# A change to a kernel

A Trainium2 kernel in raw Bass. Each change is traced through the code before it is run; then its result is given, and at the end why.

## The inputs

From the reference program:

~~~python
D_MODEL = 2048
BATCH = 1
SEQ = 256
DEPTH = 2
DEC_BATCH = 8
DEC_SEQ = 1
PAST_LEN = 2048
PAGE_SIZE = 128
N_EVEN = (DEPTH + 1) // 2
N_ODD = DEPTH // 2
EPS = 1e-6
NEG_INF = -1e30
A_HEADS = 16
A_KV_HEADS = 4
A_GROUP = A_HEADS // A_KV_HEADS
HEAD_DIM = 64
A_WIDTH = A_HEADS * HEAD_DIM
A_KV_WIDTH = A_KV_HEADS * HEAD_DIM
WINDOW = 128
SWA_BLOCK = 128
ROPE_THETA = 10000.0
CONV_DIM = D_MODEL // 2
CONV_W = 3
GLA_HEADS = 4
GLA_WIDTH = D_MODEL // 2
GLA_DV = GLA_WIDTH // GLA_HEADS
GLA_DK = GLA_DV // 2
GLA_K_WIDTH = GLA_HEADS * GLA_DK
GLA_RANK = 16
GLA_TAU = 16.0
GLA_CHUNK = 64
POOL_DIM = D_MODEL // 2
POOL_WINDOWS = (2, 4, 8, 16)
POOL_GROUPS = 4
POOL_GDIM = POOL_DIM // POOL_GROUPS
POOL_BUF = 15
D_FF = -(-8 * D_MODEL // (3 * 256)) * 256
EVEN_IN = A_WIDTH + 2 * A_KV_WIDTH + 3 * CONV_DIM
EVEN_OUT = A_WIDTH + CONV_DIM
ODD_IN = 2 * GLA_K_WIDTH + 2 * GLA_WIDTH + GLA_RANK + POOL_DIM
ODD_OUT = GLA_WIDTH + POOL_DIM
~~~

The reference program's inputs, by name, type and shape:

~~~text
x_prompt: float32 [1, 256, 2048]
x_sample: float32 [8, 1, 2048]
cache_swa_k: float32 [1, 8, 128, 4, 64]
cache_swa_v: float32 [1, 8, 128, 4, 64]
state_conv: float32 [1, 8, 2, 1024]
state_gla: float32 [1, 8, 4, 128, 256]
state_pool: float32 [1, 8, 15, 1024]
norm_mix: float32 [2, 2048]
norm_ffn: float32 [2, 2048]
w_in_even: float32 [1, 2048, 4608]
w_out_even: float32 [1, 2048, 2048]
q_norm: float32 [1, 64]
k_norm: float32 [1, 64]
attn_sinks: float32 [1, 16]
conv_w: float32 [1, 3, 1024]
w_in_odd: float32 [1, 2048, 4112]
w_out_odd: float32 [1, 2048, 2048]
w_alpha_up: float32 [1, 16, 512]
b_alpha: float32 [1, 512]
gla_out_norm: float32 [1, 256]
w_pool: float32 [1, 4, 256, 256]
pool_scale: float32 [1, 1024]
w_gate: float32 [2, 2048, 5632]
w_up: float32 [2, 2048, 5632]
w_down: float32 [2, 5632, 2048]
~~~

## The kernel

This version passes the check below. Parts that the changes do not touch are left out, as marked.

~~~python
from contextlib import ExitStack
import numpy as np
import concourse.bass as bass
from concourse import mybir
F32 = mybir.dt.float32
F32R = mybir.dt.float32r
BF16 = mybir.dt.bfloat16
I32 = mybir.dt.int32
ALU = mybir.AluOpType
ACT = mybir.ActivationFunctionType
AX = mybir.AxisListType.X
P = 128
D = 2048
TP, NB = 256, 8
T = TP + NB
KC = D // P
FF = 5632
FC = FF // P
HD, NH, NKV, GRP = 64, 16, 4, 4
PAST = 2048
EPS = 1e-6
GH, GDK, GDV = 4, 128, 256
# ... lines 23 to 28 left out
AHEAD = 3
IN_UNITS = KC // 2
EVEN_GROUPS = 9
ATT = 31
U_EVEN = 0
U_OUT_E = U_EVEN + EVEN_GROUPS * IN_UNITS
U_FFN0 = U_OUT_E + 4 * IN_UNITS
GU_ITERS = FF // COLS
DN_UNITS = FC // 2
U_DN0 = U_FFN0 + GU_ITERS * 2 * IN_UNITS
U_ODD = U_DN0 + 4 * DN_UNITS
U_OUT_O = U_ODD + 8 * IN_UNITS + 2
# ... lines 41 to 43 left out
G_EVEN = 4
G_OUT_E = G_EVEN + EVEN_GROUPS
G_FFN0 = G_OUT_E + 4
G_DN0 = G_FFN0 + 2 * GU_ITERS
G_ODD = G_DN0 + 4
G_OUT_O = G_ODD + 9
G_FFN1 = G_OUT_O + 4
G_DN1 = G_FFN1 + 2 * GU_ITERS
V_MIX, V_FFN, V_CONV, V_PSC, V_BAL, V_GLA, V_Q, V_K = 0, 32, 64, 88, 96, 100, 102, 103
# ... lines 53 to 91 left out
    return np.ascontiguousarray(np.concatenate(rows, axis=0).T)
def decoder_step(nc, a, o):
# ... lines 94 to 97 left out
    with ctx:
# ... lines 99 to 101 left out
        def put(name, shape, at, dt=F32):
# ... lines 103 to 119 left out
        acc4, sq4 = sqs[:, 0, :, :], sqs[:, 1, :, :]
# ... lines 121 to 196 left out
        ps = ctx.enter_context(nc.psum_tensor("ps", [P, 8, 512], F32))
# ... lines 198 to 202 left out
        units_done = sem("units_done")
        tile_done = sem("tile_done")
        evac_t = sem("evac_t")
        evac_g = sem("evac_g")
# ... lines 207 to 209 left out
        sq_done = sem("sq_done")
        acc_sum = sem("acc_sum")
        acc_done = sem("acc_done")
# ... lines 213 to 230 left out
        dv = sem("dv")
# ... lines 232 to 243 left out
        sc_done = sem("sc_done")
# ... lines 245 to 324 left out
        y_ok = sem("y_ok")
        d_y = sem("d_y")
        def at_turn(eng, i, step, first):
            if i is None:
                return first
            return i * step + first if isinstance(i, int) else eng.snap(i * step + first)
# ... lines 331 to 338 left out
        def split_hi(act, n, i=None, step=0, up=None):
            if beyond(n, i, step):
                return
            landed = at_turn(act, i, 16 * step // RING, 16 * (n // RING + 1))
            if up is not None:
                up = at_turn(act, i, up[1], up[0])
            free = at_turn(act, i, step, n - RING + 1)
# ... lines 346 to 348 left out
            if n >= RING:
                act.wait_ge(units_done, free)
# ... lines 351 to 353 left out
        def split_lo(dve, n, i=None, step=0):
            if beyond(n, i, step):
                return
            dve.wait_ge(hi_done, at_turn(dve, i, step, n + 1))
            for dst, src, hi in zip(pieces(wlo, n, True), pieces(raw, n), pieces(whi, n, True)):
                ins = dve.tensor_tensor(dst, src, hi.bitcast(F32), ALU.subtract)
            ins.then_inc(lo_done, 1)
        block = ctx.enter_context(nc.Block())
        @block.sync
        def _(sp):
            def load(n, w, row, col, i=None, step=0, up=None):
                p = P if up is None else HD
                src = [w[r:r + 2 * p, :].rearrange("(k p) n -> p k n", p=p)[:, :, bass.ds(col, COLS)] for r in (row, up or row)]
                if n >= RING:
                    sp.wait_ge(lo_done, at_turn(sp, i, step, n - RING + 1))
# ... lines 369 to 380 left out
            with sp.Fori(0, 2, 1) as i:
                for g, base in enumerate((2560, 3584, 1536)):
                    col = sp.snap(i * COLS + base)
                    for j in range(IN_UNITS):
                        load(n0 + IN_UNITS * g + j, w_even, 2 * P * j, col, i=i, step=3 * IN_UNITS)
            with sp.Fori(0, 2, 1) as i:
                for h in range(2):
                    col = i * (2 * COLS) + COLS * h
                    for j in range(IN_UNITS):
                        n = U_OUT_E + IN_UNITS * h + j
                        if j not in ATTN_UNITS:
                            load(n, w_out_e, 2 * P * OUT_E_ORDER[j], col, i=i, step=2 * IN_UNITS)
# ... lines 393 to 395 left out
                        load(n, w_out_e, lower, col if lower else (i * 2 + h) * COLS, i=i, step=2 * IN_UNITS, up=lower + 4 * HD)
            def ffn(layer, n_gu, n_dn):
                with sp.Fori(0, GU_ITERS, 1) as i:
                    col = sp.snap(i * COLS)
                    for h, w in enumerate((a["w_gate"][layer], a["w_up"][layer])):
                        for j in range(IN_UNITS):
                            load(n_gu + IN_UNITS * h + j, w, 2 * P * j, col, i=i, step=2 * IN_UNITS)
                with sp.Fori(0, 2, 1) as i:
                    for h in range(2):
                        col = i * (2 * COLS) + COLS * h
                        for j in range(DN_UNITS):
                            load(n_dn + DN_UNITS * h + j, a["w_down"][layer], 2 * P * j, col, i=i, step=2 * DN_UNITS)
            ffn(0, U_FFN0, U_DN0)
            n = U_ODD
            for base in ODD_COLS:
                if base is None:
# ... lines 412 to 417 left out
                else:
                    for j in range(IN_UNITS):
                        load(n, w_odd, 2 * P * j, base)
                        n += 1
            assert n == U_OUT_O
            with sp.Fori(0, 2, 1) as i:
                for h in range(2):
                    col = i * (2 * COLS) + COLS * h
                    for j in range(IN_UNITS):
                        row = 2 * P * OUT_O_ORDER[j]
                        load(U_OUT_O + IN_UNITS * h + j, w_out_o, row, col if row else (i * 2 + h) * COLS, i=i, step=2 * IN_UNITS)
            ffn(1, U_FFN1, U_DN1)
        @block.tensor
        def _(pe):
            def unit(n, yhi, ylo, k0, bank, first, last, i=None, step=0, taken=None, single=False):
                pe.wait_ge(lo_done, at_turn(pe, i, step, n + 1))
                s = n % RING
                for t in range(4):
                    if taken is not None and t < 3:
                        pe.wait_ge(evac_t, taken[0] + t)
                    if taken is not None and t == 3:
                        pe.wait_ge(evac_g, taken[1])
# ... lines 440 to 446 left out
                mm.then_inc(units_done, 1)
            def norm_sum(m):
                if m == 0:
                    pe.wait_ge(acc_done, 3)
                    chunks = 4
                else:
                    pe.wait_ge(acc_sum, m)
                    chunks = 1
                for t in range(chunks):
                    mm = pe.matmul(ps[:, 4, 0:T], ones[:, :], acc4[:, t, :], start=t == 0, stop=t == chunks - 1)
                mm.then_inc(ss_done, 1)
            def input_T(g):
                pe.wait_ge(d_x[g], 16)
                if g:
                    pe.wait_ge(evac_g, g)
# ... lines 462 to 486 left out
            def qk_sum(q, n):
# ... lines 488 to 494 left out
                for t in range(n):
                    mm = pe.matmul(ps[:, 4 + t, 0:T], blk, sq4[:, t, :], start=True, stop=True)
                mm.then_inc(qss, 1)
            def qk_rot(q, c0, n):
                pe.wait_ge(qnorm, q + 1)
                for t in range(n):
                    mm = pe.matmul(ps[:, 4 + t, 0:T], rot, qk[:, c0 + t, :], start=True, stop=True)
# ... lines 502 to 585 left out
            for u in range(EVEN_GROUPS * IN_UNITS):
# ... lines 587 to 595 left out
                if u == 5:
                    pe.wait_ge(evac_g, 4)
# ... lines 598 to 602 left out
                for q, (c0, n) in enumerate(((0, 4), (4, 4), (8, 2))):
                    if u == IN_UNITS * q + 8:
                        qk_sum(q, n)
                    if u == IN_UNITS * q + 13:
                        qk_rot(q, c0, n)
                if u == 30:
                    kv_T()
                i, at = divmod(u - ATT, 4)
                if at == 0 and 1 <= i <= 8:
                    attend(i - 1)
                if at == 0 and 0 <= i < 8:
                    scores(i)
                if at == 3 and 0 <= i < 8:
# ... lines 616 to 629 left out
            def out_proj(U, G, order, tiles, even):
                with pe.Fori(0, 2, 1) as i:
                    for h in range(2):
                        for j in range(IN_UNITS):
                            if j == 0:
                                pe.wait_ge(evac_g, at_turn(pe, i, 2, G - 1) if h == 0 else at_turn(pe, i, 2, G))
                            if h == 1 and j == 0:
                                if even:
                                    pe.wait_ge(ct_ok, 2)
                                else:
                                    pe.wait_ge(ostd, 1)
                            if even and h == 0 and j in (0, 2):
                                pe.wait_ge(conv_l, 1 + j // 2)
                            if even and h == 0 and j == 3:
                                pe.wait_ge(o_done, 9)
                            if not even and h == 0 and j in (0, 2):
                                pe.wait_ge(pml, 4 + 2 * j)
                            if not even and h == 0 and j in (4, 6):
                                pe.wait_ge(ocl, j // 2 - 1)
                            taken = None
                            if h == 0 and j == 0:
                                taken = (tiles - 2, at_turn(pe, i, 1, G))
                            unit(U + IN_UNITS * h + j, yh, yl, 2 * order[j], 4 * h, j == 0, j == IN_UNITS - 1,
                                 i=i, step=2 * IN_UNITS, taken=taken)
            def ffn(layer, U, G, m):
                def gate_up(i, peeled):
                    for h in range(2):
                        for j in range(IN_UNITS):
                            if j == 0:
                                pe.wait_ge(evac_g, at_turn(pe, i, 2, G - 1 + h))
                            if peeled and h == 0:
                                pe.wait_ge(xl_done, 4 * m + j // 2 + 1)
                            if peeled and h == 1 and j == 0:
                                pe.wait_ge(rstd_done, m + 1)
                            unit(U + IN_UNITS * h + j, xh, xl, 2 * j, 4 * h, j == 0, j == IN_UNITS - 1,
                                 i=i, step=2 * IN_UNITS)
                            if peeled and h == 0 and j == 5:
                                pe.wait_ge(evac_g, G)
                                norm_sum(m)
                gate_up(None, True)
                with pe.Fori(1, GU_ITERS, 1) as i:
                    gate_up(i, False)
                U2, G2 = U + 2 * IN_UNITS * GU_ITERS, G + 2 * GU_ITERS
                hid = GU_ITERS * (layer + 1)
                with pe.Fori(0, 2, 1) as i:
                    for h in range(2):
                        for j in range(DN_UNITS):
                            if j == 0:
                                pe.wait_ge(evac_g, at_turn(pe, i, 2, G2 - 1 + h))
# ... lines 679 to 682 left out
                            if layer == 1 and j == 0:
                                pe.wait_ge(y_ok, at_turn(pe, i, 2, 2))
                            unit(U2 + DN_UNITS * h + j, hh, hl, 2 * j, 4 * h, j == 0, j == DN_UNITS - 1,
                                 i=i, step=2 * DN_UNITS)
                            if layer == 1 and (h, j) in ((1, 2), (1, DN_UNITS - 1)):
                                k = 0 if j == 2 else 1
                                stage = (gbuf, ubuf)[k]
                                pe.wait_ge(evac_g, at_turn(pe, i, 2, G2 + k + 1))
# ... lines 691 to 696 left out
            out_proj(U_OUT_E, G_OUT_E, OUT_E_ORDER, 3 * EVEN_GROUPS, True)
            ffn(0, U_FFN0, G_FFN0, 1)
            def gate_rank():
                pe.wait_ge(evac_g, G_ODD + 2)
# ... lines 701 to 704 left out
            def att():
                pe.wait_ge(kd_ok, 1)
                pe.wait_ge(zb_ok, 1)
                for h in range(GH):
                    for n in range(NCH):
                        r = CH * (n % 2)
                        q = 2 * h + n // 2
                        mm = pe.matmul(ps[r:r + CH, 4, q * CH:(q + 1) * CH], sq4[:, h, n * CH:(n + 1) * CH],
# ... lines 713 to 722 left out
            def v_T(half):
                pe.wait_ge(evac_g, G_ODD + 4 + half)
# ... lines 725 to 744 left out
            def gla_out(h):
# ... lines 746 to 751 left out
                for e in range(2):
                    for n in range(NCH):
                        r, q = CH * (n % 2), n // 2
                        out = ps[:, 4 if n % 2 == 0 else 7, e * P + q * CH:e * P + (q + 1) * CH]
                        c0 = h * GDV + e * P
                        mm = pe.matmul(out, vtok[r:r + CH, q, c0:c0 + P], attS[r:r + CH, 2 * h + q, :],
# ... lines 758 to 797 left out
            def pool_T(half, part):
                pe.wait_ge(evac_g, G_ODD + 6 + half)
# ... lines 800 to 820 left out
            def out_sum():
# ... lines 822 to 824 left out
                for h in range(GH):
                    for e in range(2):
                        q = 2 * (h % 2) + e
                        mm = pe.matmul(ps[:, 4 + h, 0:T], ones[:, :], (sq4 if h < 2 else acc4)[:, q, :], start=e == 0, stop=e == 1)
                mm.then_inc(oss, 1)
            tiles_before = 3 * EVEN_GROUPS
            for q, (col, s0) in enumerate(zip(ODD_COLS, ODD_FIRST)):
                G = G_ODD + q
                units = IN_UNITS if col is not None else 2
                for j in range(units):
                    s = s0 + j
                    n = U_ODD + s
                    if col is None:
# ... lines 838 to 844 left out
                        mm.then_inc(units_done, 1)
                    else:
                        if q == 0:
                            pe.wait_ge(xl_done, 8 + j // 2 + 1)
                        if q == 0 and j == 0:
                            pe.wait_ge(evac_g, G - 1)
                        if q == 2 and j == 0:
                            pe.wait_ge(evac_g, G)
                        unit(n, xh, xl, 2 * j, 0, j == 0, j == IN_UNITS - 1, single=True,
                             taken=(tiles_before - 2, G) if q > 2 and j == 0 else None)
                    if s == 5:
                        pe.wait_ge(evac_g, G_ODD)
# ... lines 857 to 890 left out
            out_proj(U_OUT_O, G_OUT_O, OUT_O_ORDER, tiles_before, False)
            ffn(1, U_FFN1, G_FFN1, 3)
        @block.scalar
        def _(act):
            steps = [0]
            def own(ins):
                steps[0] += 1
                ins.then_inc(ac, 1)
                act.wait_ge(ac, steps[0])
# ... lines 900 to 903 left out
            def norm_prep(m, g, G, base, i=None):
                taken = at_turn(act, i, 2, G + 1)
                added = 3 * m + max(g - 1, 0) if i is None else at_turn(act, i, 1 + g, 3 * m)
                c0 = 4 * g
                act.wait_ge(evac_g, taken)
                if i is not None or g > 1:
                    act.wait_ge(acc_done, added)
                c = c0 if i is None else act.snap(i * 8 + c0)
                for t in range(4):
                    ins = act.activation(xh[:, c0 + t, :] if i is None else xh[:, bass.ds(c + t, 1), :],
                                         x[:, c0 + t, :] if i is None else x[:, bass.ds(c + t, 1), :], ACT.Copy,
                                         scale=vec[:, base + c0 + t:base + c0 + t + 1] if i is None
                                         else vec[:, bass.ds(c + base + t, 1)])
                ins.then_inc(xh_done, 1)
                slot = slice(min(g, 1), min(g, 1) + 1) if i is None or g else bass.ds(i, 1)
                act.activation(sqs[:, slot, :, :].rearrange("p o c t -> p (o c t)"),
                               (x[:, c0:c0 + 4, :] if i is None else x[:, bass.ds(c, 4), :]).rearrange("p c t -> p (c t)"),
                               ACT.Square).then_inc(sq_done, 1)
            def inverse_root(r, v, sums, count):
                own(act.activation(r, sums, ACT.Ln, scale=1.0 / count, bias=eps[:, :]))
                act.activation(r, r, ACT.Exp, scale=-0.5)
                return act.activation(v, sums, ACT.Identity, scale=1.0 / count, bias=eps[:, :])
            def root(m):
                act.wait_ge(ss_done, m + 1)
                inverse_root(seed[:, :], acc4[:, 0, :], ps[:, 4, 0:T], D).then_inc(std_done, 1)
            split_hi(act, 0)
            act.wait_ge(d_vec, 16)
            norm_prep(0, 0, 0, V_MIX)
            split_hi(act, 1)
            norm_prep(0, 1, 1, V_MIX)
# ... lines 934 to 974 left out
            for u in range(EVEN_GROUPS * IN_UNITS):
                n = U_EVEN + u + AHEAD
                split_hi(act, n)
                if u == 0:
                    norm_prep(0, 2, 2, V_MIX)
# ... lines 980 to 983 left out
                if u == 2:
                    norm_prep(0, 3, 3, V_MIX)
# ... lines 986 to 995 left out
                if u in (10, 11, 12, 13):
                    r, p = divmod(u - 10, 2)
                    src = a["attn_sinks"][0, 8 * p + 4 * r:8 * p + 4 * r + 4].unsqueeze(1).unsqueeze(2)
                    at = HD * r + 32 * p
                    act.dma_start(sink_col[at:at + 32, :], src.broadcast_to([4, NB, 1])).then_inc(d_sink, 16)
# ... lines 1001 to 1008 left out
                for q, (c0, nq) in enumerate(((0, 4), (4, 4), (8, 2))):
                    if u == IN_UNITS * q + 7:
                        act.wait_ge(evac_g, G_EVEN + q + 1)
                        if q:
                            act.wait_ge(qnorm, q)
                        act.activation(sq4[:, 0:nq, :], qk[:, c0:c0 + nq, :], ACT.Square).then_inc(qsq, 1)
                    if u == IN_UNITS * q + 9:
                        act.wait_ge(qss, q + 1)
                        inverse_root(ubuf[:, 0:nq, :], sq4[:, 0:nq, :], ps[:, 4:4 + nq, 0:T], HD).then_inc(qstd, 1)
# ... lines 1018 to 1033 left out
                i, at = divmod(u - ATT, 4)
                if at == 0 and 1 <= i <= 8:
                    out_hi(i - 1)
                if at == 0 and 0 <= i < 8:
                    exps(i)
                if at == 3 and 0 <= i < 8:
# ... lines 1040 to 1058 left out
            def out_proj(U, G, m, base, split_rows):
                with act.Fori(0, 2, 1) as i:
                    for h in range(2):
                        for j in range(IN_UNITS):
                            n = U + IN_UNITS * h + j + AHEAD
                            up = (16 * (h + 1), 32) if split_rows and (j + AHEAD) in ATTN_UNITS else None
                            split_hi(act, n, i=i, step=2 * IN_UNITS, up=up)
                        norm_prep(m, h, G + h, base, i=i)
            def ffn(layer, U, G, m):
                def gate_up(i, peeled):
                    for k in range(2 * IN_UNITS):
                        split_hi(act, U + k + AHEAD, i=i, step=2 * IN_UNITS)
                        if peeled and k == 5:
                            root(m)
                        if k == IN_UNITS - 1:
                            act.wait_ge(evac_g, at_turn(act, i, 2, G + 1))
                            act.activation(gbuf[:, :, :], gbuf[:, :, :], ACT.Silu).then_inc(silu_done, 1)
                    act.wait_ge(h_ready, at_turn(act, i, 1, 11 * layer + 1))
                    dst = hh[:, 0:4, :] if i is None else hh[:, bass.ds(act.snap(i * 4), 4), :]
                    act.activation(dst, ubuf[:, :, :], ACT.Copy).then_inc(hh_done, 1)
                gate_up(None, True)
                with act.Fori(1, GU_ITERS, 1) as i:
                    gate_up(i, False)
                U2, G2 = U + 2 * IN_UNITS * GU_ITERS, G + 2 * GU_ITERS
                if layer == 0:
                    with act.Fori(0, 2, 1) as i:
                        for h in range(2):
                            for j in range(DN_UNITS):
                                split_hi(act, U2 + DN_UNITS * h + j + AHEAD, i=i, step=2 * DN_UNITS)
                            norm_prep(2, h, G2 + h, V_MIX + KC, i=i)
                    return
                def rows_out(i, k):
                    col = at_turn(act, i, 2 * COLS, COLS * k)
# ... lines 1092 to 1094 left out
                    act.activation(sq4[:, :, :].rearrange("p a t -> p (a t)")[:, 0:2 * COLS], psf[:, 2048 * k:2048 * k + 2 * COLS], ACT.Copy)
                    act.activation(acc4[0:NB, :, :].rearrange("p a t -> p (a t)")[:, 0:COLS], ps[0:NB, 4 * k + 2, :], ACT.Copy).then_inc(y_ok, 1)
                    act.wait_ge(y_ok, 2 * i + k + 3)
                    act.dma_start(y_prompt[0].rearrange("(q p) d -> p q d", q=2)[:, :, bass.ds(col, COLS)],
                                  sq4[:, :, :].rearrange("p a t -> p (a t)")[:, 0:2 * COLS].rearrange("p (q d) -> p q d", q=2)
                                  ).then_inc(d_y, 16)
                    act.dma_start(y_sample.rearrange("b s d -> (b s) d")[:, bass.ds(col, COLS)],
                                  acc4[0:NB, :, :].rearrange("p a t -> p (a t)")[:, 0:COLS]).then_inc(d_y, 16)
                for i in range(2):
                    for k in range(2 * DN_UNITS):
                        split_hi(act, U2 + k + AHEAD, i=i, step=2 * DN_UNITS)
                        if k == DN_UNITS + 2:
                            rows_out(i, 0)
                    rows_out(i, 1)
            out_proj(U_OUT_E, G_OUT_E, 1, V_FFN, True)
# ... lines 1110 to 1112 left out
            act.wait_ge(evac_g, G_ODD)
            act.wait_ge(units_done, U_ODD)
# ... lines 1115 to 1144 left out
            for s in range(U_OUT_O - U_ODD):
                split_hi(act, U_ODD + s + AHEAD)
                if s == 5:
                    root(2)
                if s == 11:
                    act.wait_ge(zb_ok, 1)
                    own(act.activation(sq4[:, :, :], acc4[:, :, :], ACT.Abs))
                if s == 12:
                    own(act.activation(sq4[:, :, :], sq4[:, :, :], ACT.Exp, scale=-1.0))
                    act.activation(sq4[:, :, :], sq4[:, :, :], ACT.Ln, bias=ones[:, 0:1]).then_inc(ln_ok, 1)
                if s == 15:
                    act.wait_ge(b_ok, 1)
                    act.activation(acc4[:, :, :], gbuf[:, :, :], ACT.Exp, scale=1.0 / 16)
                    act.activation(sq4[:, :, :], gbuf[:, :, :], ACT.Exp, scale=-1.0 / 16).then_inc(eb_ok, 1)
# ... lines 1159 to 1198 left out
                for half in range(2):
# ... lines 1200 to 1216 left out
                    if s == 57 + 8 * half:
                        act.wait_ge(evac_g, G_ODD + 8 + half)
# ... lines 1219 to 1222 left out
                if s == 56:
                    act.wait_ge(so_ps, 16)
                    own(act.activation(oF[:, :, TP:T], ps[:, 7, 0:64].rearrange("p (c b) -> p c b", c=8), ACT.Copy))
                if s == 57:
                    act.wait_ge(kd_ok, 1)
                    act.activation(sq4, oF[:, 0:4, :], ACT.Square)
                    act.activation(acc4, oF[:, 4:8, :], ACT.Square).then_inc(osq, 1)
# ... lines 1230 to 1232 left out
            out_proj(U_OUT_O, G_OUT_O, 3, V_FFN + KC, False)
# ... lines 1234 to 1252 left out
        def _(dve):
            steps = [0]
            def own(ins):
                steps[0] += 1
                ins.then_inc(dv, 1)
                dve.wait_ge(dv, steps[0])
            def norm_rest(r, c0, base, i=None):
                dve.wait_ge(xh_done, at_turn(dve, i, 2, r + 1))
                c = c0 if i is None else dve.snap(i * 8 + c0)
                for t in range(4):
                    at = slice(c0 + t, c0 + t + 1) if i is None else bass.ds(c + t, 1)
# ... lines 1264 to 1269 stand in the diff
                return dve.scalar_tensor_tensor(out, scratch, 1.5, r, ALU.add, ALU.mult)
            def norm_factor(m):
                dve.wait_ge(std_done, m + 1)
                refine(seed[:, :], acc4[:, 0, :], acc4[:, 1, :], rstd[:, :]).then_inc(rstd_done, 1)
                dve.wait_ge(rstd_done, m + 1)
            def take(G, dst, scale, tiles=4, done=None):
                for t in range(tiles):
                    if t == 3:
                        dve.wait_ge(units_done, done)
                    else:
                        dve.wait_ge(tile_done, take.tiles + t + 1)
                    ins = dve.tensor_tensor(dst(t), ps[:, t, 0:T], scale, ALU.mult)
                    ins.then_inc(evac_g if t == tiles - 1 else evac_t, 1)
# ... lines 1283 to 1285 left out
            def take_input(g):
                dve.wait_ge(head_done, g + 1)
                dve.tensor_copy(x[:, 4 * g:4 * g + 4, :], ps[:, 4:8, 0:T]).then_inc(evac_g, 1)
            take_input(0)
            split_lo(dve, 0)
            norm_rest(0, 0, V_MIX)
            take_input(1)
            split_lo(dve, 1)
            norm_rest(1, 4, V_MIX)
            split_lo(dve, 2)
# ... lines 1296 to 1298 left out
            def row_max(i):
# ... lines 1300 to 1302 left out
                own(dve.reduce_max(small[:, b:b + 4], psf[:, 4 * 512:4 * 512 + 4 * nk].rearrange("p (g k) -> p g k", g=4), AX))
                own(dve.scalar_tensor_tensor(small[:, b + 4:b + 8], small[:, b:b + 4], -HD ** -0.5,
                                             nsink_row[:, 4 * kv:4 * kv + 4], ALU.mult, ALU.min))
                dve.tensor_tensor(small[:, b + 8:b + 12], small[:, b + 4:b + 8], sink_row[:, 4 * kv:4 * kv + 4],
                                  ALU.add).then_inc(negm_done, 1)
            def normalise(i):
# ... lines 1309 to 1311 left out
                own(dve.tensor_tensor(small[:, b + 12:b + 16], small[:, b + 12:b + 16], small[:, b + 16:b + 20], ALU.add))
                own(dve.reciprocal(small[:, b + 20:b + 24], small[:, b + 12:b + 16]))
                dve.tensor_tensor(prob[:, i % 2, :, 0:nk], prob[:, i % 2, :, 0:nk],
                                  small[:, b + 20:b + 24].unsqueeze(2).broadcast_to([P, GRP, nk]), ALU.mult).then_inc(pn_done, 1)
            def out_lo(i):
                q, kv, p, r, nk = item(i)
                dve.wait_ge(oh_done, i + 1)
                at = (slice(r, r + HD), slice(4 * p, 4 * p + 4), slice(q * P, (q + 1) * P))
                dve.tensor_tensor(yl[at], ps[r:r + HD, 6, :].rearrange("p (g t) -> p g t", g=4), yh[at].bitcast(F32),
                                  ALU.subtract).then_inc(o_done, 1)
            def conv(h, j):
                for t in range(4):
                    w = vec[:, V_CONV + 8 * j + 4 * h + t:V_CONV + 8 * j + 4 * h + t + 1]
                    for dst, src in ((gbuf[:, t, 0:TP], conv_in[:, t, j:j + TP]),
                                     (gbuf[:, t, TP:T], conv_in[:, t, 258 + NB * j:266 + NB * j])):
                        if j == 0:
                            ins = dve.tensor_scalar(dst, src, w, None, ALU.mult)
                        else:
                            ins = dve.scalar_tensor_tensor(dst, src, w, dst, ALU.mult, ALU.add)
                own(ins)
            for u in range(EVEN_GROUPS * IN_UNITS):
                done = U_EVEN + u + 1
# ... lines 1334 to 1339 stand in the diff
                    take_input(2)
                    norm_rest(2, 8, V_MIX)
                if u == 2:
                    take_input(3)
                    norm_rest(3, 12, V_MIX)
                if u == 16:
                    dve.wait_ge(d_sink, 16 * 5)
                    dve.wait_ge(d_vec, 16)
                    dve.wait_ge(evac_g, 4)
# ... lines 1349 to 1351 left out
                    dve.tensor_tensor(dg[:, :], ident[:, 0:HD], ident[:, HD:P], ALU.add)
                    own(dve.memset(conv_in[:, :, 0:2], 0.0))
                    own(dve.memset(qd[:, :, :, :, :], 0.0))
                if j == IN_UNITS - 1:
                    if g < 3:
                        take(G_EVEN + g, lambda t: qk[:, 4 * g + t, :] if 4 * g + t < 10 else vF[:, t - 2, :], rstd[:, :], done=done)
                    else:
                        h, part = divmod(g - 3, 3)
                        if part == 0:
                            take(G_EVEN + g, lambda t: gbuf[:, t, :], rstd[:, :], done=done)
                        elif part == 1:
                            take(G_EVEN + g, lambda t: ubuf[:, t, :], rstd[:, :], done=done)
                            dve.wait_ge(evac_g, G_EVEN + g + 1)
# ... lines 1365 to 1371 left out
                        else:
                            take(G_EVEN + g, lambda t: ubuf[:, t, :], rstd[:, :], done=done)
                if j == IN_UNITS - 1:
                    split_lo(dve, U_EVEN + u + AHEAD)
                for h in range(2):
                    if u == (48, 71)[h]:
                        dve.wait_ge(evac_g, G_EVEN + 6 + 3 * h)
# ... lines 1379 to 1386 left out
                for q, (c0, n) in enumerate(((0, 4), (4, 4), (8, 2))):
                    cs = slice(c0, c0 + n)
                    gain = vec[:, V_Q:V_Q + 1] if q < 2 else vec[:, V_K:V_K + 1]
                    if u == IN_UNITS * q + 10:
                        dve.wait_ge(qstd, q + 1)
                        own(refine(ubuf[:, 0:n, :], sq4[:, 0:n, :], gbuf[:, 0:n, :], ubuf[:, 0:n, :]))
                        dve.scalar_tensor_tensor(qk[:, cs, :], qk[:, cs, :], gain, ubuf[:, 0:n, :], ALU.mult, ALU.mult).then_inc(qnorm, 1)
                    if u == IN_UNITS * q + 13:
# ... lines 1395 to 1398 left out
                        own(dve.tensor_tensor(qk[:, cs, :], qk[:, cs, :], cos, ALU.mult))
                        dve.tensor_tensor(qk[:, cs, :], qk[:, cs, :], gbuf[:, 0:n, :], ALU.add).then_inc(qk_ready, 1)
                        dve.wait_ge(qk_ready, q + 1)
                i, at = divmod(u - ATT, 4)
                if at == 0 and 1 <= i <= 8:
                    out_lo(i - 1)
                if at == 0 and 0 <= i < 8:
                    row_max(i)
                if at == 1 and 0 <= i < 8:
# ... lines 1408 to 1414 left out
                if u == 63:
                    for p in range(2):
                        k = qk[:, 8 + p, TP:T].unsqueeze(1).broadcast_to([P, 4, NB])
                        ins = dve.tensor_tensor(prod[:, 32 * p:32 * p + 32].rearrange("p (c b) -> p c b", c=4),
                                                qk[:, 4 * p:4 * p + 4, TP:T], k, ALU.mult)
                    ins.then_inc(prod_ok, 1)
                if u == 65:
                    dve.wait_ge(sR_done, 1)
                    own(dve.reduce_max(small[:, 48:49], ps[:, 5, 0:P + 1], AX))
                    own(dve.scalar_tensor_tensor(small[:, 49:50], small[:, 48:49], -HD ** -0.5, nsink_col[:, :], ALU.mult, ALU.min))
                    dve.tensor_tensor(small[:, 50:51], small[:, 49:50], sink_col[:, :], ALU.add).then_inc(nS_done, 1)
                if u == 66:
                    dve.wait_ge(eS_done, 1)
                    own(dve.tensor_tensor(small[:, 51:52], small[:, 51:52], small[:, 52:53], ALU.add))
                    own(dve.reciprocal(small[:, 53:54], small[:, 51:52]))
                    own(dve.tensor_scalar(pS[:, 0:P + 1], pS[:, 0:P + 1], small[:, 53:54], None, ALU.mult))
                    dve.tensor_scalar(dg[:, :], dg[:, :], pS[:, P:P + 1], None, ALU.mult).then_inc(pS_ok, 1)
                if u == 68:
                    dve.wait_ge(pvS, 1)
                    dve.wait_ge(pTS_ok, 1)
                    for p in range(2):
                        v = vF[:, p, TP:T].unsqueeze(1).broadcast_to([P, 4, NB])
                        ins = dve.tensor_tensor(prod[:, 32 * p:32 * p + 32].rearrange("p (c b) -> p c b", c=4),
                                                pTS[:, P + 32 * p:P + 32 * p + 32].rearrange("p (c b) -> p c b", c=4), v, ALU.mult)
                    own(ins)
                    for r in range(2):
                        rows = slice(HD * r, HD * (r + 1))
                        mine = ps[rows, 7, 0:P].rearrange("p (q b r c) -> p q r c b", q=2, b=NB, r=2)[:, :, r, :, :]
                        sums = prod[rows, :].rearrange("p (q c b) -> p q c b", q=2, c=4)
                        ins = dve.tensor_tensor(sums, mine, sums, ALU.add)
                    ins.then_inc(oS_ok, 1)
                if u == 69:
                    dve.wait_ge(oh_done, 9)
# ... lines 1448 to 1473 stand in the diff
                            dve.wait_ge(units_done, at_turn(dve, i, 2 * IN_UNITS, U + IN_UNITS))
                            dve.tensor_tensor(gbuf[:, :, :], ps[:, 0:4, 0:T], scale, ALU.mult).then_inc(evac_g, 1)
                    dve.wait_ge(units_done, at_turn(dve, i, 2 * IN_UNITS, U + 2 * IN_UNITS))
                    dve.tensor_tensor(ubuf[:, :, :], ps[:, 4:8, 0:T], scale, ALU.mult).then_inc(evac_g, 1)
                    evac_g_then = at_turn(dve, i, 2, G + 2)
                    silu_done_then = at_turn(dve, i, 1, it + 1)
                    dve.wait_ge(evac_g, evac_g_then)
                    dve.wait_ge(silu_done, silu_done_then)
                    dve.tensor_tensor(ubuf[:, :, :], ubuf[:, :, :], gbuf[:, :, :], ALU.mult).then_inc(h_ready, 1)
                    at = slice(0, 4) if i is None else bass.ds(dve.snap(i * 4), 4)
                    dve.wait_ge(hh_done, at_turn(dve, i, 1, it + 1))
                    dve.tensor_tensor(hl[:, at, :], ubuf[:, :, :], hh[:, at, :].bitcast(F32), ALU.subtract).then_inc(hid_done, 1)
                gate_up(None, True)
# ... lines 1487 to 1500 stand in the diff
                        for j in range(DN_UNITS):
                            split_lo(dve, U2 + DN_UNITS * h + j + AHEAD, i=i, step=2 * DN_UNITS)
                        c = 8 * i + 4 * h
                        stage = (gbuf, ubuf)[h]
                        dve.wait_ge(units_done, U2 + DN_UNITS * (2 * i + h + 1))
                        if i:
# ... lines 1507 to 1513 stand in the diff
            def gla_states(h):
                dve.wait_ge(dl_ps, h + 1)
                if h >= 2:
                    dve.wait_ge(go_ps, h - 1)
                    dve.wait_ge(d_go[h % 2], 16)
                own(dve.tensor_copy(st[:, h % 2, 0, :], ps[:, 5, 0:GDV]))
                for n in range(1, NCH):
                    ins = dve.scalar_tensor_tensor(st[:, h % 2, n, :], st[:, h % 2, n - 1, :],
                                                   acc4[:, h, CH * n + CH - 1:CH * n + CH],
                                                   ps[:, 5 + n % 2, (n // 2) * GDV:(n // 2 + 1) * GDV], ALU.mult, ALU.add)
                    if n < NCH - 1:
                        own(ins)
                ins.then_inc(st_ok, 1)
            def dec_state(q):
# ... lines 1528 to 1530 left out
                for k in range(2):
                    h = 2 * hp + k
                    ins = dve.scalar_tensor_tensor(sgl[:, q % 4, k, :], sgl[:, q % 4, k, :], acc4[:, h, TP + b:TP + b + 1],
                                                   ps[:, 5 + q % 2, k * GDV:(k + 1) * GDV], ALU.mult, ALU.add)
                ins.then_inc(sg_ok, 1)
            def window_means(g):
# ... lines 1537 to 1546 left out
                dve.scalar_tensor_tensor(dmix[:, :, 16:TP], sm[:, :, 16:TP], 1.0 / w, u[:, :, 16:TP], ALU.mult, ALU.subtract)
                dve.tensor_tensor(dmix[:, :, 0:16], sm[:, :, 0:16], cnt, ALU.mult)
                own(dve.reduce_sum(small[:, 0:16].rearrange("p (c b) -> p c b", c=2),
                                   ext[:, cp:cp + 2, 271:399].rearrange("p c (b j) -> p c b j", b=NB)[:, :, :, 16 - w:16], AX))
                dve.tensor_tensor(dmix[:, :, 0:16], dmix[:, :, 0:16], u[:, :, 0:16], ALU.subtract)
                dve.scalar_tensor_tensor(dmix[:, :, TP:T], small[:, 0:16].rearrange("p (c b) -> p c b", c=2), 1.0 / w, new,
                                         ALU.mult, ALU.subtract).then_inc(dmix_ok, 1)
            for s in range(U_OUT_O - U_ODD):
                done = U_ODD + s + 1
# ... lines 1556 to 1561 stand in the diff
                    take(G_ODD, lambda t: qg[:, t, :], rstd[:, :], done=done)
                if q == 1:
                    dve.wait_ge(units_done, done)
                    dve.tensor_tensor(zr[:, :], ps[0:16, 0, 0:T], rstd[0:16, :], ALU.mult).then_inc(evac_g, 1)
                if q == 2:
                    take(G_ODD + 2, lambda t: kg[:, t, :], rstd[:, :], done=done)
                if q in (3, 4):
                    if q == 4:
                        dve.wait_ge(vt_ps, 1)
                    take(G_ODD + q, lambda t: vf[:, t, :], rstd[:, :], done=done)
                if q in (5, 6):
# ... lines 1573 to 1575 left out
                    for t in range(4):
                        if t == 3:
                            dve.wait_ge(units_done, done)
# ... lines 1579 to 1581 left out
                        dve.tensor_tensor(ext[:, t, 286:399:16], ps[:, t, TP:T], rstd[:, TP:T], ALU.mult
                                          ).then_inc(evac_g if t == 3 else evac_t, 1)
                    take.tiles += 3
                if q in (7, 8):
                    take(G_ODD + q, lambda t: gbuf[:, t, :], rstd[:, :], done=done)
                if q is not None:
                    split_lo(dve, U_ODD + s + AHEAD)
                if s == 10:
                    dve.wait_ge(gk_ps, 1)
                    for h in range(GH):
                        ins = dve.tensor_scalar(acc4[:, h, :], ps[:, 4 + h, 0:T], vec[:, V_BAL + h:V_BAL + h + 1], None, ALU.add)
# ... lines 1593 to 1596 left out
                if s == 13:
                    dve.wait_ge(ln_ok, 1)
                    dve.wait_ge(zb_ok, 1)
                    own(dve.scalar_tensor_tensor(acc4[:, :, :], acc4[:, :, :], 0.0, sq4[:, :, :], ALU.min, ALU.subtract))
                if s == 14:
                    dve.wait_ge(d0_ok, 3)
                    flat = [z[:, :, :].rearrange("p h t -> p (h t)") for z in (gbuf, d0, acc4)]
                    dve.tensor_tensor_scan(flat[0], flat[1], flat[2], 0.0, ALU.mult, ALU.add).then_inc(b_ok, 1)
                if s == 17:
                    scale = GDK ** -0.5
                    dve.wait_ge(eb_ok, 1)
                    dve.wait_ge(evac_g, G_ODD + 3)
                    dve.wait_ge(b_ok, 1)
                    own(dve.tensor_scalar(qsamp[:, :, :], qg[:, :, TP:T], scale, None, ALU.mult))
                    dve.scalar_tensor_tensor(qg[:, :, :], qg[:, :, :], scale, acc4[:, :, :], ALU.mult, ALU.mult)
                    dve.tensor_tensor(sq4[:, :, :], kg[:, :, :], sq4[:, :, :], ALU.mult).then_inc(kd_ok, 1)
# ... lines 1613 to 1640 left out
                if s == 59:
                    dve.wait_ge(ostd, 1)
                    dve.wait_ge(go_ok, 4)
                    own(refine(vf[:, :, :], ubuf[:, :, :], sq4, vf[:, :, :]))
                if 0 <= s - 40 < 16:
                    dec_state(s - 40)
                for half in range(2):
# ... lines 1648 to 1656 left out
                    if s == 60 + 2 * half:
                        for t in range(4):
                            c = 4 * half + t
                            ins = dve.scalar_tensor_tensor(oF[:, c, :], oF[:, c, :], vec[:, V_GLA + c % 2:V_GLA + c % 2 + 1],
                                                           vf[:, c // 2, :], ALU.mult, ALU.mult)
                        own(ins)
                    hs = slice(4 * half, 4 * half + 4)
                    if s == (61, 65)[half]:
                        dve.wait_ge(sg_silu, half + 1)
                        dve.tensor_tensor(oF[:, hs, :], oF[:, hs, :], gbuf[:, :, :], ALU.mult).then_inc(oc_ok, 1)
                    if s == (63, 65)[half]:
# ... lines 1668 to 1674 stand in the diff
            steps = [0]
            def own(ins):
# ... lines 1677 to 1700 stand in the diff
            pool.wait_ge(ms_done, 2)
            pool.memset(d0[:, :, 0:TP:CH], 0.0).then_inc(d0_ok, 2)
            pool.memset(d0[:, :, TP:T], 0.0).then_inc(d0_ok, 1)
            def window_sums(g):
                w, cp = WIN[g], 2 * (g % 2)
                pool.wait_ge(evac_g, G_ODD + 6 + g // 2)
                pool.wait_ge(pad_ok, 1)
                pool.wait_ge(b_ok, 1)
                if g:
                    pool.wait_ge(dmix_ok, g)
                src = ext[:, cp:cp + 2, 0:PB + TP]
                k, n, lvl = 1, PB + TP, 0
                while k < w:
                    n -= k
                    dst = tree[:, lvl, :, 0:n]
                    ins = pool.tensor_tensor(dst, src[:, :, 0:n], src[:, :, k:k + n], ALU.add)
                    k *= 2
                    if k < w:
                        own(ins)
                    src, lvl = dst, 1 - lvl
# ... lines 1721 to 1727 stand in the diff
        "w_gate", "w_up", "w_down"]
_OUTS = [(1, TP, D), (NB, 1, D), (1, 1, P, NKV, HD), (1, 1, P, NKV, HD), (1, 1, 2, 1024), (1, 1, GH, GDK, GDV),
         (1, 1, PB, 1024), (1, NB, P, NKV, HD), (1, NB, P, NKV, HD), (1, NB, 2, 1024), (1, NB, GH, GDK, GDV),
         (1, NB, PB, 1024)]
def kernel(**inputs):
    import concourse.bacc as bacc
    from concourse.bass_utils import run_bass_kernel_spmd
    arrays = {n: np.ascontiguousarray(inputs[n]) for n in _INS}
    arrays["consts"] = constants()
# ... lines 1737 to 1743 left out
~~~

## The check

Each version is built for the chip and then run in the instruction-level simulator with its race detector on. The run must end, and the outputs must be finite and agree with the reference within bounds. A version can fail by a data race, a semaphore race, a deadlock, NaN or inf, wrong values, a read of memory that it has not written, or a refusal by the build. The simulator fills memory that was never written with NaN and refuses most reads of bytes that still belong to an earlier tile.

## Change 1, to the kernel above

~~~diff
--- before.py
+++ after.py
@@ -1264,6 +1264,15 @@
                     g = vec[:, base + c0 + t:base + c0 + t + 1] if i is None else vec[:, bass.ds(c + base + t, 1)]
                     ins = dve.scalar_tensor_tensor(xl[:, at, :], x[:, at, :], g, xh[:, at, :].bitcast(F32), ALU.mult, ALU.subtract)
                 ins.then_inc(xl_done, 1)
+            def add_squares(m, g):
+                dve.wait_ge(sq_done, 4 * m + g + 1)
+                if g > 1:
+                    dve.wait_ge(acc_done, 3 * m + g - 1)
+                dve.tensor_tensor(acc4, acc4, sq4, ALU.add).then_inc(acc_done, 1)
+                if g == 3 and m:
+                    dve.wait_ge(acc_done, 3 * m + 3)
+                    own(dve.tensor_tensor(acc4[:, 0:2, :], acc4[:, 0:2, :], acc4[:, 2:4, :], ALU.add))
+                    dve.tensor_tensor(acc4[:, 0, :], acc4[:, 0, :], acc4[:, 1, :], ALU.add).then_inc(acc_sum, 1)
             def refine(r, v, scratch, out):
                 own(dve.tensor_tensor(scratch, r, r, ALU.mult))
                 own(dve.scalar_tensor_tensor(scratch, scratch, -0.5, v, ALU.mult, ALU.mult))
@@ -1334,6 +1343,8 @@
                 g, j = divmod(u, IN_UNITS)
                 if j < IN_UNITS - 1:
                     split_lo(dve, U_EVEN + u + AHEAD)
+                if u in (0, 2, 4):
+                    add_squares(0, u // 2 + 1)
                 if u == 5:
                     norm_factor(0)
                 if u == 0:
@@ -1448,26 +1459,29 @@
                     dve.wait_ge(oS_ok, 1)
                     dve.tensor_tensor(yl[:, 0:8, TP:T], prod[:, :].rearrange("p (c b) -> p c b", c=8),
                                       yh[:, 0:8, TP:T].bitcast(F32), ALU.subtract).then_inc(o_done, 1)
-            def residual(G, U, c0, i):
-                h = (c0 // 4) % 2
-                c = dve.snap(i * 8 + c0)
-                dve.wait_ge(units_done, at_turn(dve, i, residual.step, U + 1))
-                at = bass.ds(c, 4)
-                dve.tensor_tensor(x[:, at, :], ps[:, 4 * h:4 * h + 4, 0:T], x[:, at, :], ALU.add).then_inc(evac_g, 1)
-            def out_proj(U, G, r0, base):
-                residual.step = 2 * IN_UNITS
-                with dve.Fori(0, 2, 1) as i:
-                    for h in range(2):
-                        for j in range(IN_UNITS):
-                            split_lo(dve, U + IN_UNITS * h + j + AHEAD, i=i, step=2 * IN_UNITS)
-                        residual(G + h, U + IN_UNITS * (h + 1) - 1, 4 * h, i)
-                        norm_rest(r0 + h, 4 * h, base, i=i)
+            def residual(done, q):
+                h = q % 2
+                dve.wait_ge(units_done, done)
+                dve.tensor_tensor(x[:, 4 * q:4 * q + 4, :], ps[:, 4 * h:4 * h + 4, 0:T], x[:, 4 * q:4 * q + 4, :],
+                                  ALU.add).then_inc(evac_g, 1)
+            def down(U, units, m, base):
+                for q in range(4):
+                    for j in range(units):
+                        split_lo(dve, U + units * q + j + AHEAD)
+                        if q > 1 and j == 2:
+                            add_squares(m, q - 1)
+                    residual(U + units * (q + 1), q)
+                    norm_rest(4 * m + q, 4 * q, base)
+            def out_proj(U, m, base):
+                down(U, IN_UNITS, m, base)
             def ffn(layer, U, G, m):
                 scale = rstd[:, :].unsqueeze(1).broadcast_to([P, 4, T])
                 it = 11 * layer
                 def gate_up(i, peeled):
                     for k in range(2 * IN_UNITS):
                         split_lo(dve, U + k + AHEAD, i=i, step=2 * IN_UNITS)
+                        if peeled and k == 2:
+                            add_squares(m, 3)
                         if peeled and k == 5:
                             norm_factor(m)
                         if k == IN_UNITS - 1:
@@ -1487,14 +1501,8 @@
                 with dve.Fori(1, GU_ITERS, 1) as i:
                     gate_up(i, False)
                 U2, G2 = U + 2 * IN_UNITS * GU_ITERS, G + 2 * GU_ITERS
-                residual.step = 2 * DN_UNITS
                 if layer == 0:
-                    with dve.Fori(0, 2, 1) as i:
-                        for h in range(2):
-                            for j in range(DN_UNITS):
-                                split_lo(dve, U2 + DN_UNITS * h + j + AHEAD, i=i, step=2 * DN_UNITS)
-                            residual(G2 + h, U2 + DN_UNITS * (h + 1) - 1, 4 * h, i)
-                            norm_rest(8 + h, 4 * h, V_MIX + KC, i=i)
+                    down(U2, DN_UNITS, 2, V_MIX + KC)
                     return
                 for i in range(2):
                     for h in range(2):
@@ -1507,7 +1515,7 @@
                             dve.wait_ge(y_ps, 2)
                         dve.tensor_tensor(stage[:, :, :], ps[:, 4 * h:4 * h + 4, 0:T], x[:, c:c + 4, :],
                                           ALU.add).then_inc(evac_g, 1)
-            out_proj(U_OUT_E, G_OUT_E, 4, V_FFN)
+            out_proj(U_OUT_E, 1, V_FFN)
             ffn(0, U_FFN0, G_FFN0, 1)
             take.tiles = 3 * EVEN_GROUPS
             group_end = {s0 + (IN_UNITS if c is not None else 2) - 1: q for q, (c, s0) in enumerate(zip(ODD_COLS, ODD_FIRST))}
@@ -1556,6 +1564,8 @@
                 q = group_end.get(s)
                 if q is None:
                     split_lo(dve, U_ODD + s + AHEAD)
+                if s == 2:
+                    add_squares(2, 3)
                 if s == 5:
                     norm_factor(2)
                 if q == 0:
@@ -1668,7 +1678,7 @@
                         dve.wait_ge(och, half + 1)
                         dve.wait_ge(oc_ok, half + 1)
                         dve.tensor_tensor(yl[:, hs, :], oF[:, hs, :], yh[:, hs, :].bitcast(F32), ALU.subtract).then_inc(ocl, 1)
-            out_proj(U_OUT_O, G_OUT_O, 12, V_FFN + KC)
+            out_proj(U_OUT_O, 3, V_FFN + KC)
             ffn(1, U_FFN1, G_FFN1, 3)
         @block.gpsimd
         def _(pool):
@@ -1677,24 +1687,10 @@
                 steps[0] += 1
                 ins.then_inc(pl, 1)
                 pool.wait_ge(pl, steps[0])
-            def add_squares(m):
-                for g in range(1, 4):
-                    pool.wait_ge(sq_done, 4 * m + g + 1)
-                    if g > 1:
-                        pool.wait_ge(acc_done, 3 * m + g - 1)
-                    pool.tensor_tensor(acc4, acc4, sq4, ALU.add).then_inc(acc_done, 1)
-                if m == 0:
-                    return
-                pool.wait_ge(acc_done, 3 * m + 3)
-                own(pool.tensor_tensor(acc4[:, 0:2, :], acc4[:, 0:2, :], acc4[:, 2:4, :], ALU.add))
-                pool.tensor_tensor(acc4[:, 0, :], acc4[:, 0, :], acc4[:, 1, :], ALU.add).then_inc(acc_sum, 1)
             pool.memset(eps[:, :], EPS).then_inc(ms_done, 1)
             pool.memset(ones[:, :], 1.0).then_inc(ms_done, 1)
             pool.wait_ge(ms_done, 2)
             pool.memset(small[:, :], 0.0).then_inc(y_ok, 2)
-            add_squares(0)
-            add_squares(1)
-            add_squares(2)
             pool.wait_ge(evac_g, G_ODD)
             pool.wait_ge(units_done, U_ODD)
             own(pool.memset(d0[:, :, :], 1.0))
@@ -1721,7 +1717,6 @@
                 ins.then_inc(tree_ok, 1)
             for g in range(4):
                 window_sums(g)
-            add_squares(3)
 _INS = ["x_prompt", "x_sample", "cache_swa_k", "cache_swa_v", "state_conv", "state_gla", "state_pool",
         "norm_mix", "norm_ffn", "w_in_even", "w_out_even", "q_norm", "k_norm", "attn_sinks", "conv_w",
         "w_in_odd", "w_out_odd", "w_alpha_up", "b_alpha", "gla_out_norm", "w_pool", "pool_scale",
~~~

### Trace

1. The hunks in order.
 - DVE gains `add_squares(m, g)`. It touches acc4, sq4, `sq_done`, `acc_done`, `acc_sum` and, through `own`, `dv`.
 - The even loop calls it at u = 0, 2, 4.
 - `residual` and `out_proj` are replaced by an unrolled `residual(done, q)` and `down`. They touch x, PSUM banks 0–3 and 4–7, `evac_g`, `units_done`. Peeled `gate_up` adds a call at k = 2.
 - Layer 0's down loop becomes `down(U2, DN_UNITS, 2, V_MIX + KC)`.
 - Both `out_proj` calls take m = 1 or 3.
 - The odd loop adds a call at s = 2.
 - Pool loses its `add_squares` and all four calls.

2. Unit and residual counts. The old wait was `U + 1` plus i·step, with U + IN_UNITS·(h+1) − 1 passed in. That gives U+16, U+32, then U+48, U+64. The new `U + units * (q + 1)` gives 16, 32, 48, 64 past U. With DN_UNITS = 22 the values are 22, 44, 66, 88 in both. Banks are `4 * h` with h = q % 2, as PE's `4 * h`. The x slice is 4q..4q+3, as the old i·8 + 4h. `norm_rest(4 * m + q, 4 * q, base)` waits `xh_done` 4m+q+1. For m = 1 that is 5, 6, 7, 8; the old r0 = 4 gave 5, 6 and then 7, 8. The layer-0 values 9–12 and the last projection's 13–16 agree too.

3. Unrolled splits. `split_lo(dve, U + units * q + j + AHEAD)` waits `hi_done` n+1 with the whole n in Python, and addresses `pieces(raw, n)`. The old form used the i = 0 slot plus a moving count. ACT still uses the looped form, so both agree on a slot when 32 and 44 are multiples of RING, which the earlier loop also required. The calls stay at one per unit, so `lo_done` keeps its count.

4. m = 0 by hand. Before the loop DVE takes inputs 0 and 1, and ACT issues `norm_prep` 0 and 1, so `sq_done` reaches 2. At u = 0 DVE splits unit 3 and adds g = 1 (`sq_done` ≥ 2), so `acc_done` = 1. Then `take_input(2)` raises `evac_g` to 3. ACT at u = 0 waits `evac_g` 3 and `acc_done` 1, both supplied. At u = 2 the add needs `sq_done` 3 and `acc_done` 1, then input 3 follows. ACT's fourth group waits `acc_done` 2. At u = 4 the add needs `sq_done` 4 and gives `acc_done` 3. PE's `norm_sum(0)` waits exactly 3. DVE reaches `norm_factor(0)` only at u = 5, so no cycle appears.

5. Could `down` stall against ACT? For m = 1, q = 2: ACT's looped `norm_prep` has added = 3 + i·(1+g). That is 3, 3 for q = 0, 1, then 4 for q = 2 and 5 for q = 3. DVE at q = 2, j = 2 adds g = 1, waiting `sq_done` 6. ACT issued that square before the first `split_hi` of the same q. `acc_done` becomes 4 before DVE's residual 2. At q = 3, j = 2 `sq_done` 7 and `acc_done` 4 lead to 5, which ACT's last group needs. The third add comes at k = 2 with `sq_done` 8. PE needs `acc_sum` 1 only after unit U+5, whose split DVE issued at that same k = 2 before the add. There is no wait cycle.

6. m = 2 and m = 3. After layer 0's down part `acc_done` is 8. At s = 2 the add waits `sq_done` 12, giving 9 and then `acc_sum` 2, before PE's norm at s = 5. For m = 3 the first ACT group waits 9. The adds give 10, 11, 12 and `acc_sum` 3. The old Pool total was the same.

7. Same-engine hazards on DVE, where the Trainium skill's Vector page says the drain does not make a read-after-write safe. The second and third adds wait on `acc_done` for the previous one. The halving add waits `acc_done` 3m+3 and is inside `own`, so the final add reads completed data. The scratch acc4[:, 1, :] in `norm_factor` is written after `std_done`, which follows `ss_done`, which follows `acc_sum` (or `acc_done` 3). `own` counts in Python, and none of the new calls sits inside a Fori: `gate_up(None, True)` and `down` are static.

8. Can ACT overwrite sq4 while DVE reads it? Group g+1's square waits `acc_done` from the add of group g. The q = 0 square into acc4 waits `evac_g` from a residual issued after the earlier norm finished. ACT's square of qk into sq4 at u = 7 follows the reciprocal root, which waited `ss_done`, itself after `acc_done` 3. For m = 3 the earlier sq4 reader on DVE is `own(refine(vf..., sq4, ...))` at s = 59, complete before residual 0.

9. What did the removed Pool block carry? Pool waits `ms_done` 2 for the eps and ones memsets, and its `acc_done` increments came after that wait. `norm_sum` reads `ones[:, :]` after waiting `acc_done` alone, and `inverse_root` reads `eps[:, :]` after `ss_done`. With DVE making `acc_done`, this chain no longer orders those memsets. Is there another? The printed lines of PE and ACT hold no `ms_done` wait, but the ACT prologue (934–974) and PE's lines 587–595 and 598–602 are left out. `ms_done` is its own semaphore although Pool has `own` with `pl` for local waits, which fits waiters on other engines. The deciding lines are left out, so this stays open. A miss would be a race on ones or eps.

10. The memset of `small` raises `y_ok` by 2. DVE's first write of `small` is far later, and the three lines at 1349–1351 are left out. Pool's `acc_done` came after that memset only in issue order, and the Trainium skill says Pool instructions are no barrier between the Q7 cores, so that old path was not a proper completion order.

11. Remaining Pool code. The d0 memsets keep `evac_g` G_ODD and `units_done` U_ODD, and `window_sums` keeps its waits on `b_ok`, `pad_ok`, `dmix_ok`. Nothing there used acc4 or sq4. Legality: acc4 and sq4 are fp32 SBUF operands with the same partitions, in place with exact overlap. No name is left dangling, since every `residual.step` is gone.

12. Weighing. Counts, slots, banks and the acc/sq handshakes all agree, and no cycle was found. The riskiest access is PE's read of `ones` and ACT's read of `eps` with the Pool chain gone. No printed line closes it; only a dedicated `ms_done` with unseen waiters would. The forecast leans narrowly to a pass, with a data race on those constants as the likeliest failure.

Verdict before the run: it passes the check (chance of passing: 57 in 100).

### Result

The version failed with a data race.

~~~text
RaceCondition: Single-core race (core 0)
WRITE(small_68) without proper synchronization with prior op WRITE(small_68) which is Pool instruction #7, but this WRITE is only synchronized with Pool instructions through #6.
Prior Instruction I-15531 :  PL Memset out=[dt.float32@small_68_set:[[64, 128], [1, 64]]] mode=Const constant=0  update:S[y_ok]+=2
Current Instruction I-13866 : DVE TensorReduce wait:S[sc_done]>=1 out=[dt.float32@small_68_set:[[64, 128], [1, 4]]] in=[dt.float32@ps_set+2048:[[4096, 128], [128, 4], [1, 128]]] op=AluOpType.max axis=AxisListType.X  update:S[dv]++1
~~~

## Trying a fix

The message sets `pool.memset(small[:, :], 0.0)`, Pool instruction #7, whose completion is `y_ok` += 2, against `reduce_max(small[:, b:b + 4], ...)` in `row_max` on DVE, whose `sc_done` >= 1 reaches Pool only through #6. In the kernel above, the Pool adds followed this memset and raised `acc_done`, which preceded the norm and hence DVE's later work. The change deletes `add_squares(0)` from Pool and lets DVE raise `acc_done`, so no count from #7 onward reaches DVE; a late memset may erase the maxima. Step 10 sees the memset but dismisses it. DVE must wait for `y_ok` 2. The setup at `u == 16` precedes the first `row_max` at u = 31, and ACT's increments of `y_ok` come only in the last down part. Later writers are likely ordered through DVE.

~~~diff
--- before.py
+++ after.py
@@ -1355,4 +1355,5 @@
                     norm_rest(3, 12, V_MIX)
                 if u == 16:
+                    dve.wait_ge(y_ok, 2)
                     dve.wait_ge(d_sink, 16 * 5)
                     dve.wait_ge(d_vec, 16)
~~~

The wait counts the memset's own completion, so the write in `row_max` is ordered after Pool #7. It cannot deadlock: the memset needs only `ms_done` 2. ACT's increments of `y_ok` need residuals that DVE issues much later, so they are ordered after the wait. PE's sum over `ones` at u = 5 precedes the reported write, which suggests those constants are covered. The remaining risk is a left-out buffer that relied on the Pool chain in the odd layer. Chance of passing: 83 in 100.

The patched version passed the check.

The run confirms that waiting for `y_ok` 2 before the first `row_max` is enough for the check; the patched version was not run on a chip. This cures the fault by waiting for the memset's own completion, and gives up no part of the change. The wait sits at u = 16, after `norm_factor(0)`, so the pass does not lean on it for the first norm's `ones` and `eps`. That later writers are ordered through DVE remains a guess at left-out lines.

## Why change 1 failed

The rule, from the message and the Trainium skill's overview: engines run independently, so a write after a write across engines needs a semaphore path.

Before the change that path ran from the adds on Pool's queue through PE's `pe.wait_ge(acc_done, 3)`, `ss_done`, ACT's `root` and `std_done` to `norm_factor(0)` at u = 5.

On a chip nothing orders the two writes in the failing version either, and a late memset would zero live maxima. The long gap makes that unlikely; not run.

The trace in hindsight. Step 10 had the right place and let it go: "DVE's first write of `small` is far later". Distance in program order was taken for an order, and left-out lines were mentioned although `row_max`, which writes `small`, is printed. Searching the printed code for `y_ok` shows waits only on PE and ACT, both in the final down projection.

Step 10 also dismissed the old path wrongly. The Q7 warning concerns reading partitions another core wrote. Here the memset and the adds span all 128 partitions from the same start, so each core finishes its share of the memset before its share of the add, and the add's completion needs all eight cores.

Step 9 asked the right question about the removed chain, but of `ones` and `eps`; step 12 ranked only those. The patched version passed with its new wait placed after `norm_factor(0)`, whose `std_done` follows the first use of both. So their order does not come from that wait; it likely comes from `ms_done` waits in left-out lines.

Steps 2 and 3 take `IN_UNITS` as 16, but `KC // 2` is 8: the projection waits are 8, 16, 24 and 32 past U, and the looped step is 16, not 32. Old and new waits still agree, so the conclusion of step 2 holds.

To carry over. When work moves off an engine's queue, list every earlier instruction on that queue whose completion its semaphores implied, and check that each later conflicting access to those bytes from other engines (at least one of the two is a write) still has a semaphore path.
